# A change to a kernel

A Trainium2 kernel in raw Bass. Each change is traced through the code before it is run; then its result is given, and at the end why.

## The inputs

From the reference program:

~~~python
D_MODEL = 2048
BATCH = 1
SEQ = 256
DEPTH = 1
GRID_W = 64
CTX_LEN = 256
EPS = 1e-6
F32 = jnp.float32
SSD_D_INNER = 2048
SSD_HEADDIM = 64
SSD_HEADS = SSD_D_INNER // SSD_HEADDIM
SSD_GROUPS = 4
SSD_STATE = 128
SSD_CHUNK = 128
SSD_CONV = 5
SSD_GN = SSD_GROUPS * SSD_STATE
SSD_XBC = SSD_D_INNER + 2 * SSD_GN
HY_WIDTH = 2048
HY_ORDER = 2
HY_SHORT = 3
HY_EMB = 33
HY_BANDS = (HY_EMB - 1) // 2
HY_FILTER_HIDDEN = 64
HY_DECAY_TARGET = 1e-2
HY_FAST_DECAY_PCT = 0.3
HY_SLOW_DECAY_PCT = 1.5
N_BRANCH = 2
COL_Z = 0
COL_XBC = COL_Z + SSD_D_INNER
COL_DT = COL_XBC + SSD_XBC
COL_HY = COL_DT + 2 * SSD_HEADS
COL_GATE = COL_HY + (HY_ORDER + 1) * HY_WIDTH
IN_COLS = COL_GATE + N_BRANCH * D_MODEL
MOE_GROUPS = 4
MOE_PER_GROUP = 4
MOE_EXPERTS = MOE_GROUPS * MOE_PER_GROUP
MOE_HIDDEN = 512
MOE_TOPK = 2
kernel_name = 'hybrid_ssd_hyena_hmoe_dit_block'
~~~

The reference program's inputs, by name, type and shape:

~~~text
x: float32 [1, 256, 2048]
c: float32 [1, 2048]
ctx: float32 [1, 256, 2048]
c_ctx: float32 [2048]
ada_w: float32 [1, 2048, 12288]
ada_b: float32 [1, 12288]
norm1_g: float32 [1, 2048]
w_in: float32 [1, 2048, 15424]
ssd_conv_w: float32 [1, 5, 3072]
ssd_conv_b: float32 [1, 3072]
ssd_dt_bias: float32 [1, 2, 32]
ssd_a_log: float32 [1, 2, 32]
ssd_d: float32 [1, 32]
ssd_norm_g: float32 [1, 2048]
w_ssd_out: float32 [1, 2048, 2048]
hy_conv_w: float32 [1, 3, 6144]
hy_conv_b: float32 [1, 6144]
hy_f_w1: float32 [1, 33, 64]
hy_f_b1: float32 [1, 64]
hy_f_freq1: float32 [1, 64]
hy_f_w2: float32 [1, 64, 64]
hy_f_b2: float32 [1, 64]
hy_f_freq2: float32 [1, 64]
hy_f_w3: float32 [1, 64, 8192]
hy_bias: float32 [1, 2, 2048]
w_hy_out: float32 [1, 2048, 2048]
gate_b: float32 [1, 4096]
w_o: float32 [1, 2048, 2048]
norm2_g: float32 [1, 2048]
moe_w_rg: float32 [1, 2048, 4]
moe_b_rg: float32 [1, 4]
moe_w_re: float32 [1, 2048, 16]
moe_b_re: float32 [1, 16]
moe_w_gate: float32 [1, 16, 2048, 512]
moe_w_up: float32 [1, 16, 2048, 512]
moe_w_down: float32 [1, 16, 512, 2048]
final_g: float32 [2048]
~~~

## The kernel

This version passes the check below. Parts that the changes do not touch are left out, as marked.

~~~python
import math
from contextlib import ExitStack
import numpy as np
import concourse.bass as bass
from concourse import mybir
F32 = mybir.dt.float32
F32R = mybir.dt.float32r
ACT = mybir.ActivationFunctionType
ALU = mybir.AluOpType
AX_X = mybir.AxisListType.X
ds = bass.ds
P = 128
D = 2048
L = 256
KT = D // P
TT = L // P
GRID_W = 64
ROWS = L // GRID_W
# ... lines 19 to 34 left out
PADW = GRID_W + 4
XPAD = ROWS * PADW
CPAD = L + 4
# ... lines 38 to 48 left out
def shape_constants():
# ... lines 50 to 57 left out
    decay = np.exp(-t[:, None] * deltas[None, :]).astype(np.float32)
    j = np.arange(P)
    order = [j, j + 1, L - 1 - j, np.where(j == 0, L - 1, L - j)]
    dec = np.stack([decay[o] for o in order], axis=1)
# ... lines 62 to 68 left out
    at = L / 2 - 0.5 - n
# ... lines 70 to 78 left out
    return {"tri": as32(tri.transpose(1, 0, 2)), "feats": as32(feats.T), "decay": as32(dec),
# ... lines 80 to 88 left out
    def at(self, back=0):
# ... lines 90 to 102 left out
class Stream:
# ... lines 104 to 111 left out
    def hi(self, j, a):
        return self.k.w_hi[:, j % HL, :].rearrange("p (a n) -> p a n", a=a)
    def lo(self, j, a):
        return self.k.w_lo[:, j % HL, :].rearrange("p (a n) -> p a n", a=a)
# ... lines 116 to 126 left out
                sp.sem_inc(self.slots_free, 1)
                if j + RAW < per:
                    self.load(sp, j, src(i, j + RAW))
                elif last:
                    self.load(sp, j, following(j + RAW - per))
                else:
                    self.load(sp, j, src(i + 1, j + RAW - per))
        if iters > 1:
            with sp.Fori(0, iters - 1) as i:
                one(i, False)
        one(iters - 1, True)
    def split_hi(self, act, i, per, j):
        self.wait_full(act, i, per, j)
        act.wait_ge(self.w_used, i * per + (j + 1 + self.base))
        act.activation(self.k.w_hi[:, j % HL, :], self.k.raw[:, j % RAW, :], ACT.Copy).then_inc(self.hi_ready, 1)
    def split_lo(self, dve, i, per, j):
        dve.wait_ge(self.hi_ready, i * per + (j + 1 + self.base))
        dve.tensor_tensor(self.k.w_lo[:, j % HL, :], self.k.raw[:, j % RAW, :],
                          self.k.w_hi[:, j % HL, :].bitcast(F32), ALU.subtract).then_inc(self.lo_ready, 1)
def mm3(pe, out, lhs, rhs, start, stop):
    pe.matmul(out, lhs[0], rhs[0], start=start, stop=False)
    pe.matmul(out, lhs[0], rhs[1], start=False, stop=False)
    return pe.matmul(out, lhs[1], rhs[0], start=False, stop=stop)
def build(nc, io, consts):
    ctx = ExitStack()
    with ctx:
        k = Box()
        addr = [(nc.sbuf_base + 63) // 64 * 64]
        end = nc.sbuf_usable_end
        def place(name, shape, dt=F32, at=None):
            size = -(-4 * int(np.prod(shape[1:])) // 32) * 32
            where = addr[0] if at is None else at
            t = nc.alloc_sbuf_tensor_at(name, list(shape), dt, offset=where)
            assert where + size <= end, (name, where + size - end)
            if at is None:
                addr[0] += size
            k.where[name] = (where, where + size)
            return t
        def after(name):
            return k.where[name][1]
        def sem(name):
            return ctx.enter_context(nc.semaphore(name))
        def sems(phase, *names):
            return [sem(f"{phase}_{n}") for n in names]
        k.where = {}
        k.pool_turn = sem("pool_turn")
        k.own = Steps(sem("dve_own"))
        k.psum = [ctx.enter_context(nc.psum_tensor(f"bank{b}", [P, 512], F32)) for b in range(8)]
        k.raw = place("raw", [P, RAW, SUB])
        k.w_hi = place("w_hi", [P, HL, SUB], F32R)
# ... lines 177 to 182 stand in the diff
        k.modc = place("modc", [P, 2, KT, 2])
        k.cpad = place("cpad", [P, KT, 32])
        k.small = place("small", [P, 64])
        k.hmid = place("hmid", [P, L])
        free = addr[0]
        st = Stream(k, sem)
        def vec(name, tile, of=None):
            c = VEC_AT[name] + tile
            return k.vcol[:, c:c + 1] if of is None else k.vcol[of, c:c + 1]
        ada_w = wview(io["ada_w"][0])
        w_in = wview(io["w_in"][0])
        def ada_src(i, j):
            return ada_w[:, j // 2:j // 2 + 1, ds(i * D + (j % 2) * SUB, SUB)]
        def ada_strips(pe, bank, j, w):
            kt = j // 2
            for n in range(2):
                strip = 2 * (j % 2) + n
                mm = pe.matmul(bank[32 * strip:32 * strip + 32, :], k.cpad[:, kt, :], w[:, 0, n * 512:(n + 1) * 512],
                               start=(kt == 0), stop=(kt == KT - 1))
            return mm
        def col_src(w, c0, cols_per_iter, i, j):
            cb, q = j // 4, j % 4
            return w[:, 4 * q:4 * q + 4, ds(i * cols_per_iter + c0 + cb * 256, 256)]
        def row_src(w, c0, cols_per_iter, i, j):
            cb, q = j // 8, j % 8
            return w[:, 2 * q:2 * q + 2, ds(i * cols_per_iter + c0 + cb * 512, 512)]
        def xbc_src(i, j):
            return col_src(w_in, COL_XBC, 512, i, j)
        def z_src(i, j):
            return row_src(w_in, 0, GC, i, j)
        toks = place("p1_toks", [P, 4, D], at=free)
        mrow = place("p1_mrow", [P, 2, 512], at=after("p1_toks"))
        rows = place("p1_rows", [P, VEC_SLOTS, P], at=after("p1_mrow"))
        junk = place("p1_junk", [P, D], at=k.where["h_lo"][0])
        feats = place("p1_feats", [EMB, 2 * L], at=after("p1_rows"))
        fw1 = place("p1_fw1", [EMB, FILT], at=after("p1_feats"))
        fw2 = place("p1_fw2", [P, FILT], at=after("p1_fw1"))
        fvec = place("p1_fvec", [P, 4], at=after("p1_fw2"))
        farg = place("p1_farg", [P, 2, L], at=after("p1_fvec"))
        full = place("p1_full", [P, 4, 512], at=k.where["p1_toks"][0])
        xt = place("p1_xt", [P, KT, 2 * L], at=k.where["w_hi"][0])
        assert after("p1_xt") <= after("w_lo")
        s = Box()
        (s.in_rows, s.in_c, s.in_tok, s.in_small, s.colT, s.cols, s.cact, s.raw_used, s.mrow, s.mT, s.mod, s.act, s.h1mm, s.h1arg, s.hm, s.tokT, s.xt, s.fulls, s.hi, s.lo, s.norm) = sems(
            "p1", "in_rows", "in_c", "in_tok", "in_small", "colT", "cols", "cact", "raw_used", "mrow", "mT", "mod", "act",
            "h1mm", "h1arg", "hm", "tokT", "xt", "fulls", "hi", "lo", "norm")
        ROT = 1.5 * 2.0 ** 23
        with nc.Block() as block:
# ... lines 231 to 251 left out
            def _(pool):
# ... lines 253 to 257 left out
                for half in range(2):
                    rows_ = slice(half * FILT, (half + 1) * FILT)
                    pool.dma_start(fw2[rows_, :], io["hy_f_w2"][0]).then_inc(s.in_small, 16)
                    for n, name in enumerate(["hy_f_b1", "hy_f_freq1", "hy_f_b2", "hy_f_freq2"]):
# ... lines 262 to 264 left out
            def _(pe):
# ... lines 266 to 301 left out
                for half in range(2):
                    rows_ = slice(half * FILT, (half + 1) * FILT)
# ... lines 304 to 312 left out
            def _(act):
                own = Steps(s.act)
                act.wait_ge(s.cols, 2)
# ... lines 316 to 335 left out
                for kt in range(KT):
                    for v in range(2):
                        ins = act.activation(k.h_hi[:, v, kt, :], xt[:, kt, v * L:(v + 1) * L], ACT.Identity,
                                             bias=k.modc[:, 0, kt, v:v + 1], scale=k.modc[:, 1, kt, v:v + 1])
                    ins.then_inc(s.hi, 1)
            @block.vector
            def _(dve):
                own = k.own
                dve.memset(k.cpad[:], 0.0).then_inc(s.cols, 1)
                dve.wait_ge(s.colT, 1)
                dve.tensor_copy(k.vcol[:, 0:2 * KT], k.psum[4][:, 0:2 * KT]).then_inc(s.cols, 1)
# ... lines 347 to 349 left out
                def sine_argument(bank, b, freq):
                    own.own(dve, dve.tensor_scalar(farg[:, 0, :], bank[:, 0:L], fvec[:, b:b + 1],
# ... lines 352 to 373 left out
                dve.tensor_copy(k.vcol[:, 0:VEC_N], k.psum[4][:, 0:VEC_N]).then_inc(s.cols, 1)
# ... lines 375 to 392 left out
                dve.wait_ge(s.cols, 3)
                dve.wait_ge(s.xt, KT)
                def modulated(kt):
                    if kt >= 4:
                        dve.wait_ge(s.lo, kt - 3)
# ... lines 398 to 402 left out
                for kt in range(KT):
# ... lines 404 to 406 left out
                    dve.wait_ge(s.hi, kt + 1)
                    dve.tensor_tensor(k.h_lo[:, :, kt, :], full[:, kt % 4, :].rearrange("p (v n) -> p v n", v=2),
                                      k.h_hi[:, :, kt, :].bitcast(F32), ALU.subtract).then_inc(s.lo, 1)
# ... lines 410 to 414 left out
        pad = place("p2_pad", [P, 2, XPAD + CPAD], at=after("wdt"))
        acc = place("p2_acc", [P, 2, CH_XC], at=after("p2_pad"))
        s = Box()
        (s.padded, s.conved, s.silud, s.turned, s.tok_copied, s.zeroed,
         s.wdt) = sems(
            "p2", "padded", "conved", "silud", "turned", "tok_copied", "zeroed", "wdt")
        with nc.Block() as block:
# ... lines 422 to 427 left out
            def _(pool):
                pool.memset(pad[:], 0.0).then_inc(s.zeroed, 1)
            @block.tensor
            def _(pe):
                pe.sem_inc(st.w_used, HL)
                pe.sem_inc(s.turned, 4)
                def project(i, p, both):
                    pe.wait_ge(s.padded, i * 4 + 2 * p + 2)
                    n = 512 if both else L
                    for q in range(4):
                        j = 4 * p + q
                        pe.wait_ge(st.lo_ready, i * 8 + j + 1 + st.base)
                        for c in range(2):
                            for kk in range(4):
                                kt = 4 * q + kk
                                w = (st.hi(j, 4)[:, kk, c * P:(c + 1) * P], st.lo(j, 4)[:, kk, c * P:(c + 1) * P])
                                h = ((k.h_hi[:, :, kt, :], k.h_lo[:, :, kt, :]) if both else
                                     (k.h_hi[:, 0, kt, :], k.h_lo[:, 0, kt, :]))
                                mm = mm3(pe, k.psum[2 * p + c][:, 0:n], w, h, kt == 0, kt == KT - 1)
                        mm.then_inc(st.w_used, 1)
                def turn(i, p):
                    pe.wait_ge(s.silud, i * 4 + 2 * p + 4)
                    pe.wait_ge(s.tok_copied, i * 4 + 2 * p + 2)
                    for c in range(2):
# ... lines 452 to 454 left out
                        tr.then_inc(s.turned, 1)
# ... lines 456 to 467 left out
            def _(act):
                act.sem_inc(s.padded, 4)
                act.sem_inc(s.silud, 2)
                act.wait_ge(s.zeroed, 1)
                def copy_out(i, p, both):
                    act.wait_ge(st.w_used, i * 8 + 4 * p + 4 + HL + st.base)
                    act.wait_ge(s.conved, i * 4 + 2 * p + 2)
                    for c in range(2):
                        x = pad[:, c, 0:XPAD].rearrange("p (r n) -> p r n", r=ROWS)[:, :, 2:2 + GRID_W]
                        ins = act.activation(x, k.psum[2 * p + c][:, 0:L].rearrange("p (r n) -> p r n", r=ROWS),
                                             ACT.Copy)
                        if both:
                            ins = act.activation(pad[:, c, XPAD + 2:XPAD + 2 + L], k.psum[2 * p + c][:, L:2 * L],
                                                 ACT.Copy)
                        ins.then_inc(s.padded, 1)
                def silu(i, p, both):
                    act.wait_ge(s.conved, i * 4 + 2 * p + 4)
                    if both:
                        act.wait_ge(s.turned, i * 4 + 2 * p + 2)
                    for c in range(2):
                        dst = k.xbc_act[:, 2 * p + c, :] if both else k.ct[:, 2 * p + c, :]
                        x = acc[:, c, 0:XPAD].rearrange("p (r n) -> p r n", r=ROWS)[:, :, 0:GRID_W]
# ... lines 490 to 517 left out
            def _(dve):
                own = k.own
                dve.sem_inc(s.conved, 2)
                dve.sem_inc(s.tok_copied, 4)
                def conv(i, p, both):
                    dve.wait_ge(s.padded, i * 4 + 2 * p + 6)
# ... lines 524 to 528 left out
                    for c in range(2):
                        own.inc(dve.tensor_scalar(acc[:, c, 0:n], pad[:, c, 0:n], w(VEC_AT["ssd_conv_w"], c),
                                                  w(VEC_AT["ssd_conv_b"], c), ALU.mult, ALU.add))
                    for tap in range(1, CONV):
                        for c in range(2):
                            dve.wait_ge(own.sem, own.at(1))
                            ins = dve.scalar_tensor_tensor(
                                out=acc[:, c, 0:n], in0=pad[:, c, tap:tap + n],
# ... lines 537 to 540 left out
                    dve.sem_inc(s.conved, 2)
                def tokens(i, p):
                    for c in range(2):
                        dve.wait_ge(s.turned, i * 4 + 2 * p + c + 5)
# ... lines 545 to 567 left out
        ch, cl = k.where["h_hi"][0] + 4 * KT * L, k.where["h_lo"][0] + 4 * KT * L
# ... lines 569 to 574 left out
        hi0, lo0 = k.where["w_hi"][0], k.where["w_lo"][0]
# ... lines 576 to 590 left out
        u4 = place("p3_u", [P, 4, 256], at=k.where["p3_xw"][0])
        arow = place("p3_arow", [P, 512], at=k.where["wdt"][0])
# ... lines 593 to 603 left out
        with nc.Block() as block:
# ... lines 605 to 631 left out
            def _(pe):
                pe.wait_ge(s.dt_lo, 1)
                w = (wdt_hi.rearrange("p (kt n) -> p kt n", n=64), wdt_lo.rearrange("p (kt n) -> p kt n", n=64))
                for t in range(4):
                    src, half = t // TT, t % TT
                    for kt in range(KT):
                        h = (k.h_hi[:, src, kt, half * P:(half + 1) * P], k.h_lo[:, src, kt, half * P:(half + 1) * P])
# ... lines 639 to 644 left out
                def total(n, d, *terms):
                    for m, (table, t) in enumerate(terms):
# ... lines 647 to 660 left out
                for d, (first, second) in enumerate(((3, 2), (2, 3))):
# ... lines 662 to 664 left out
                with pe.Fori(0, GROUPS) as g:
                    def ada(part):
                        if part == 0:
                            pe.wait_ge(s.ada_row, g + 1)
                        for j in range(4 * part, 4 * part + 4):
# ... lines 670 to 688 left out
                    for bank, c, state in ((5, 0, h0[:, 0, :]), (6, 0, hin[:, 1, :]), (7, 1, hin[:, 0, :]),
                                           (1, 1, h0[:, 1, :])):
                        mm = pe.matmul(k.psum[bank][:], cgt[:, c * P:(c + 1) * P], state, start=True, stop=True)
# ... lines 692 to 899 left out
        (z.gate, z.yz, z.sq, z.ms, z.root, z.scaled, z.turned, z.full, z.hi, z.lo, z.sig, z.kept, z.kept0) = sems(
            "p4", "gate", "yz", "sq", "ms", "root", "scaled", "turned", "full", "hi", "lo", "sig", "kept", "kept0")
# ... lines 902 to 912 left out
        def hy_src(j):
            i, part, b = j // 24, j % 24 // 8, j % 8
            return w_in[:, 4 * (b % 4):4 * (b % 4) + 4, ds(i * 512 + COL_HY + part * D + (b // 4) * 256, 256)]
# ... lines 916 to 929 left out
        def gated_projection(phase, half, src, following):
# ... lines 931 to 935 left out
            with nc.Block() as block:
# ... lines 937 to 940 left out
                def _(pe):
                    with pe.Fori(0, 8) as i:
                        for j in range(8):
# ... lines 944 to 948 left out
                            for c in range(2):
                                for kk in range(4):
                                    kt = 4 * (j % 4) + kk
                                    a = ((k.h_hi[:, 0, kt, :], k.h_lo[:, 0, kt, :]) if j < 4 else
                                         (k.ys_hi[:, kt, :], k.ys_lo[:, kt, :]))
                                    cols = slice(c * P, (c + 1) * P)
                                    mm = mm3(pe, k.psum[2 * (j // 4) + c][:, 0:L],
                                             (st.hi(j, 4)[:, kk, cols], st.lo(j, 4)[:, kk, cols]), a,
# ... lines 957 to 967 left out
                                    ins = act.activation(
                                        g[:, c, :], k.psum[c][:, 0:L], ACT.Sigmoid,
                                        bias=k.vcol[:, ds(i * 2 + (VEC_AT["gate_b"] + half * KT + c), 1)])
                                ins.then_inc(s.gated, 1)
                @block.vector
                def _(dve):
                    own = k.own
                    dve.sem_inc(s.merged, 1)
                    def merge(i):
                        dve.wait_ge(s.gated, i + 2)
                        dve.wait_ge(st.w_used, i * 8 + 8 + HL + st.base)
                        for c in range(2):
                            dst = (k.merged[:, ds(i * 2 + c, 1), :] if half == 0 else
                                   prod[:, c:c + 1, :])
                            ins = dve.tensor_tensor(dst, k.psum[2 + c][:, 0:L].unsqueeze(1), g[:, c:c + 1, :], ALU.mult)
                        if half == 0:
                            ins.then_inc(s.merged, 1)
                        else:
                            own.own(dve, ins)
                            m = k.merged[:, ds(i * 2, 2), :]
                            dve.tensor_tensor(m, m, prod[:], ALU.add).then_inc(s.merged, 1)
                    for j in range(8):
                        st.split_lo(dve, 0, 8, j)
                    with dve.Fori(1, 8) as i:
                        own.enter(i, half, 1)
                        for j in range(4):
                            st.split_lo(dve, i, 8, j)
                        merge(i - 1)
                        for j in range(4, 8):
                            st.split_lo(dve, i, 8, j)
                        own.leave(8)
                    merge(7)
            st.done += 64
            st.base += 64
        fwd = place("p6_fwd", [P, 4, P], at=ch)
        spec = place("p6_spec", [P, 4, P], at=after("p6_fwd"))
        idft = place("p6_idft", [P, 4, L], at=after("p6_spec"))
        decay = place("p6_decay", [P, 4, 512], at=after("p6_idft"))
        assert after("p6_decay") <= ch + 4 * KT * L
        brow = place("p6_brow", [1, 512], at=k.where["tri"][0] + 4 * P)
        w3 = place("p6_w3", [P, 512], at=k.where["cpad"][0])
        pad = place("p6_pad", [P, 2, XPAD], at=low)
        v = place("p6_v", [P, 4, L], at=after("p6_pad"))
        x1 = place("p6_x1", [P, 4, L], at=after("p6_v"))
        x2 = place("p6_x2", [P, 4, L], at=after("p6_x1"))
        fold = place("p6_fold", [P, 4, 2, P], at=after("p6_x2"))
        tok = place("p6_tok", [P, 2, 512], at=after("p6_fold"))
# ... lines 1015 to 1024 stand in the diff
        LEAD = (CONV - HY_SHORT) // 2
        NB = 31
        def lanes(i):
            return 6 if i < 4 else 7
        with nc.Block() as block:
            @block.sync
            def _(sp):
                st.feed(sp, 1, 192, branch_src, st.lo_ready, lambda j: hyo_src(0, j))
            @block.gpsimd
            def _(pool):
                pool.wait_ge(z.lo, GROUPS)
                pool.memset(pad[:], 0.0).then_inc(s.zeroed, 1)
                def load_filter(n):
                    if n:
                        pool.wait_ge(s.bfly, n)
                    o = n % 2
                    cols = slice((n // 2) * 512, (n // 2) * 512 + 512)
                    for b in range(2):
                        pool.dma_start(w3[b * FILT:(b + 1) * FILT, :], w3_d[:, o, b, cols]).then_inc(s.w3, 16)
                    pool.dma_start(brow[:], io["hy_bias"][0, o:o + 1, cols]).then_inc(s.w3, 16)
                def load_decay(i):
                    pool.dma_start(decay[:], consts["decay"][:, :, i * 512:(i + 1) * 512]).then_inc(s.decay, 16)
                def fold_v(i):
                    pool.wait_ge(s.conved, 6 * i + 2)
                    if i:
                        pool.wait_ge(s.turned, 2 * i)
                    pool.tensor_tensor(fold[:, :, 0, :], v[:, :, 0:P], v[:, :, 255:127:-1], ALU.add)
                    pool.tensor_tensor(fold[:, :, 1, :], v[:, :, 0:P], v[:, :, 255:127:-1],
                                       ALU.subtract).then_inc(s.folded, 1)
                def fold_z(i):
                    pool.wait_ge(s.z2, i + 1)
                    pool.wait_ge(s.turned, 2 * i + 1)
                    pool.tensor_tensor(fold[:, :, 0, :], x1[:, :, 0:P], x1[:, :, 255:127:-1], ALU.add)
                    pool.tensor_tensor(fold[:, :, 1, :], x1[:, :, 0:P], x1[:, :, 255:127:-1],
                                       ALU.subtract).then_inc(s.folded, 1)
                def absolute_sum(n):
                    pool.wait_ge(s.nabs, n + 1)
                    pool.tensor_tensor(ktab[:, 0:2, :], ktab[:, 0:2, :], ktab[:, 2:4, :], ALU.add).then_inc(s.pool, 1)
                    pool.wait_ge(s.pool, n + 1)
                    pool.tensor_tensor(ktab[:, 0, :], ktab[:, 0, :], ktab[:, 1, :], ALU.add).then_inc(s.nadd, 1)
                load_filter(0)
                load_decay(0)
                pool.dma_start(fwd[:], consts["fwd"]).then_inc(s.tables, 16)
                pool.dma_start(spec[:], consts["spec"]).then_inc(s.tables, 16)
                pool.dma_start(idft[:], consts["idft"]).then_inc(s.tables, 16)
                for i in range(5):
                    if i:
# ... lines 1072 to 1082 left out
            def _(pe):
                def z_round(i):
                    if i >= 2:
                        pe.wait_ge(z.gate, i - 1)
                    for j in range(8):
                        n = 8 * i + j
                        pe.wait_ge(st.lo_ready, n + 1 + st.base)
                        for kk in range(2):
                            kt = 2 * j + kk
                            for t in range(TT):
                                tok_ = slice(t * P, (t + 1) * P)
                                mm = mm3(pe, k.psum[4 * (i % 2) + t][:], (k.h_hi[:, 0, kt, tok_], k.h_lo[:, 0, kt, tok_]),
                                         (st.hi(n, 2)[:, kk, :], st.lo(n, 2)[:, kk, :]), kt == 0, kt == KT - 1)
                        mm.then_inc(st.w_used, 1)
                def z_turn(i):
                    pe.wait_ge(z.scaled, i + 1)
                    if i:
                        pe.wait_ge(z.full, i)
                    for c in range(4):
                        for t in range(TT):
                            tr = pe.transpose(k.psum[2 + c // 2][:, (c % 2) * L + t * P:(c % 2) * L + (t + 1) * P],
                                              gz[:, t, c * P:(c + 1) * P], k.ident)
                    tr.then_inc(z.turned, 1)
                def quarter(n, q, banks, a):
                    pe.wait_ge(st.lo_ready, n + 1 + st.base)
                    for c in range(2):
                        for kk in range(4):
                            kt = 4 * q + kk
                            cols = slice(c * P, (c + 1) * P)
                            mm = mm3(pe, k.psum[banks + c][:, 0:L],
                                     (st.hi(n, 4)[:, kk, cols], st.lo(n, 4)[:, kk, cols]),
                                     (a[0][:, kt, :], a[1][:, kt, :]), kt == 0, kt == KT - 1)
                    mm.then_inc(st.w_used, 1)
                def out_slab(n):
                    b, q = out_step(n)
                    if b < 2 and q == 0:
                        pe.wait_ge(z.gate, GROUPS)
                    if b == 2 and q == 0:
                        pe.wait_ge(z.kept0, 1)
                    if b > 2 and q == 0:
                        pe.wait_ge(z.kept, b - 2)
                    if b < 2:
                        pe.wait_ge(z.lo, q + 1)
                    quarter(OUT0 + n, q, 4 + 2 * (b % 2), (k.ys_hi, k.ys_lo))
                z_round(0)
                for i in range(1, GROUPS):
                    z_round(i)
                    z_turn(i - 1)
                pe.wait_ge(z.gate, GROUPS - 1)
                for q in range(4):
                    quarter(GATE0 + q, q, 0, (k.h_hi[:, 0], k.h_lo[:, 0]))
                for n in range(32):
                    out_slab(n)
                    if n == 2:
                        z_turn(GROUPS - 1)
                pe.wait_ge(z.sig, 1)
# ... lines 1139 to 1150 stand in the diff
                                         (st.hi(j, 4)[:, kk, cols], st.lo(j, 4)[:, kk, cols]),
                                         (k.h_hi[:, 0, kt, :], k.h_lo[:, 0, kt, :]), kt == 0, kt == KT - 1)
                        mm.then_inc(st.w_used, 1)
                def filters(n):
                    if n == 0:
                        pe.wait_ge(z.kept, 7)
                    pe.wait_ge(s.w3, 48 * n + 48)
                    if n:
                        pe.wait_ge(s.prod, n)
                    for m in range(4):
                        if m >= 2:
                            pe.wait_ge(s.hmul, 4 * n + m - 1)
                        f = slice((m % 2) * FILT, (m % 2 + 1) * FILT)
                        pe.matmul(k.psum[6 + m % 2][:], k.hmid[f, (m // 2) * P:(m // 2 + 1) * P], w3[f, :],
                                  start=True, stop=True).then_inc(s.hgen, 1)
                def norms(n):
                    pe.wait_ge(s.nadd, n + 1)
                    pe.matmul(k.psum[6][0:1, :], k.ones[:, 0:1], ktab[:, 0, :], start=True, stop=True)
                    for c in range(4):
                        mm = pe.matmul(k.psum[7][:, c:c + 1], ktab[:, 0, c * P:(c + 1) * P], k.ones[:, 0:1],
                                       start=True, stop=True)
                    mm.then_inc(s.nsum, 1)
                def spectrum(n):
                    pe.wait_ge(s.bfly, n + 1)
                    for m in range(4):
                        if m >= 2:
                            pe.wait_ge(s.kcopy, 4 * n + m - 1)
                        pe.matmul(k.psum[6 + m % 2][:], spec[:, m, :], hs[:, m, :], start=True,
                                  stop=True).then_inc(s.kmm, 1)
                def turn(n):
                    pe.wait_ge(s.folded, n + 1)
                    if n % 2 == 0 and n:
                        pe.wait_ge(s.full, n // 2)
                    for part in range(2):
                        for c in range(4):
                            tr = pe.transpose(k.psum[4 + part][:, c * P:(c + 1) * P], fold[:, c, part, :], k.ident)
                    tr.then_inc(s.turned, 1)
                def forward(n):
                    pe.wait_ge(s.tcopied, n + 1)
                    pe.wait_ge(s.kcopy, 4 * n + 4)
                    for m in range(4):
                        mm = pe.matmul(k.psum[4 + m][:], fwd[:, m, :], tok[:, m // 2, :], start=True, stop=True)
                    mm.then_inc(s.umm, 1)
                def inverse(n):
                    pe.wait_ge(s.prod, n + 1)
                    for c in range(4):
                        for f in range(4):
                            mm = pe.matmul(k.psum[4 + c // 2][:, (c % 2) * L:(c % 2 + 1) * L],
# ... lines 1199 to 1224 left out
            def _(act):
                def gate(i):
                    act.wait_ge(st.w_used, 8 * i + 8 + HL + st.base)
                    if i:
                        act.wait_ge(z.turned, i)
# ... lines 1230 to 1241 left out
                def z_highs(i):
                    act.wait_ge(z.full, i + 1)
                    act.activation(k.ys_hi[:, 4 * i:4 * i + 4, :], full4[:], ACT.Copy).then_inc(z.hi, 1)
# ... lines 1245 to 1274 left out
                act.wait_ge(s.zeroed, 1)
                def copy_out(b):
                    act.wait_ge(st.w_used, HY0 + 4 * b + 4 + HL + st.base)
                    if b < 24:
                        if b:
                            act.wait_ge(s.conved, b)
                        for c in range(2):
                            dst = pad[:, c, :].rearrange("p (r n) -> p r n", r=ROWS)[:, :, 2:2 + GRID_W]
                            ins = act.activation(dst, k.psum[2 * (b % 2) + c][:, 0:L]
                                                 .rearrange("p (r n) -> p r n", r=ROWS), ACT.Copy)
                    else:
                        g = b - 24
                        act.wait_ge(s.folded, 7)
# ... lines 1288 to 1293 left out
                    ins.then_inc(s.padded, 1)
# ... lines 1295 to 1301 left out
                def keep_turned(n):
                    act.wait_ge(s.turned, n + 1)
                    if n:
                        act.wait_ge(s.prod, n)
                    for part in range(2):
                        ins = act.activation(tok[:, part, :], k.psum[4 + part][:], ACT.Copy)
                    ins.then_inc(s.tcopied, 1)
                def highs(i):
                    act.wait_ge(s.full, i + 1)
                    act.activation(k.ys_hi[:, 4 * i:4 * i + 4, :], x2[:], ACT.Copy).then_inc(s.hi, 1)
# ... lines 1312 to 1337 left out
            def _(dve):
                own = k.own
                def gated(i):
                    dve.wait_ge(z.gate, i + 1)
                    dve.tensor_tensor(gz[:], gz[:], k.y[:, :, i * GC:(i + 1) * GC], ALU.mult).then_inc(z.yz, 1)
                def norm(i):
                    dve.wait_ge(z.sq, i * 2 + 2)
                    dve.tensor_scalar(nrm[:, 2:4], nrm[:, 0:2], 1.0 / GC, EPS, ALU.mult, ALU.add).then_inc(z.ms, 1)
                    dve.wait_ge(z.root, i + 1)
                    own.own(dve, dve.reciprocal(nrm[:, 6:8], nrm[:, 4:6]))
                    for t in range(TT):
                        ins = dve.tensor_scalar(gz[:, t, :], gz[:, t, :], nrm[:, 6 + t:7 + t], None, ALU.mult)
                    ins.then_inc(z.scaled, 1)
                def z_lows(i):
                    dve.wait_ge(z.turned, i + 1)
                    if i:
                        dve.wait_ge(z.lo, i)
                    for c in range(4):
                        ins = dve.tensor_scalar(full4[:, c, :], k.psum[2 + c // 2][:, (c % 2) * L:(c % 2) * L + L],
                                                vec("ssd_norm_g", 4 * i + c), None, ALU.mult)
                    ins.then_inc(z.full, 1)
                    dve.wait_ge(z.hi, i + 1)
                    dve.tensor_tensor(k.ys_lo[:, 4 * i:4 * i + 4, :], full4[:],
                                      k.ys_hi[:, 4 * i:4 * i + 4, :].bitcast(F32), ALU.subtract).then_inc(z.lo, 1)
                def first_out():
                    dve.wait_ge(z.sig, 1)
                    dve.wait_ge(st.w_used, OUT0 + 7 + HL + st.base)
                    for c in range(2):
                        ins = dve.tensor_tensor(k.merged[:, c, :], k.merged[:, c, :], k.psum[4 + c][:, 0:L], ALU.mult)
                    ins.then_inc(z.kept0, 1)
                for n in range(HY0):
                    st.split_lo(dve, 0, 192, n)
                    i = n // 8
                    if n <= 38:
                        if 2 <= i and n % 8 == 1:
                            z_lows(i - 2)
                        if i and n % 8 == 3:
                            gated(i - 1)
                        if i and n % 8 == 5:
                            norm(i - 1)
                    if n == 41:
                        z_lows(GROUPS - 1)
                    if n == 45:
                        first_out()
                def splits(b):
                    for q in range(4):
                        st.split_lo(dve, 0, 192, HY0 + 4 * b + q)
                def rows_of(a):
                    return a.rearrange("p (r n) -> p r n", r=ROWS)
# ... lines 1387 to 1392 stand in the diff
                        dve.wait_ge(s.folded, 2 * i)
                    if i and part == 2:
                        dve.wait_ge(s.hi, i)
                    tile = i * 4 + part * KT + 2 * half
                    dst = (v, x1, x2)[part]
                    def w(name, c, tap=0):
                        col = VEC_AT[name] + tile + c + tap * 3 * KT
                        return k.vcol[:, col:col + 1]
                    def tap(c, t):
                        return rows_of(pad[:, c, :])[:, :, LEAD + t:LEAD + t + GRID_W]
                    out = [rows_of(dst[:, 2 * half + c, :]) for c in range(2)]
                    for c in range(2):
                        own.inc(dve.tensor_scalar(out[c], tap(c, 0), w("hy_conv_w", c), w("hy_conv_b", c),
                                                  ALU.mult, ALU.add))
                    for t in (1, 2):
                        for c in range(2):
                            dve.wait_ge(own.sem, own.at(1 if t == 1 else 1 - c))
                            ins = dve.scalar_tensor_tensor(out=out[c], in0=tap(c, t), scalar=w("hy_conv_w", c, t),
                                                           in1=out[c], op0=ALU.mult, op1=ALU.add)
                            if t == 1:
                                own.inc(ins)
                    ins.then_inc(s.conved, 1)
                def merge(g):
                    dve.wait_ge(s.padded, 24 + g + 1)
                    m = k.merged[:, 2 * g + 2:2 * g + 4, :]
                    dve.tensor_tensor(m, m, v[:, 2 * (g % 2):2 * (g % 2) + 2, :], ALU.mult).then_inc(s.merged, 1)
                def decayed(n):
                    if n % 2 == 0:
                        dve.wait_ge(s.decay, 16 * (n // 2) + 16)
                    if n:
                        dve.wait_ge(s.vmm, n)
                    for m in range(4):
                        dve.wait_ge(s.hgen, 4 * n + m + 1)
                        dve.tensor_tensor(hs[:, m, :], k.psum[6 + m % 2][:], decay[:, m, :],
                                          ALU.mult).then_inc(s.hmul, 1)
                def inv_norm(n, c):
                    at = 40 + 4 * (n % 2) + c
                    return k.small[:, at:at + 1]
                def taps(n):
                    dve.wait_ge(s.nsum, n + 1)
                    own.inc(dve.tensor_tensor(brow[:], brow[:], k.psum[6][0:1, :], ALU.mult))
                    at = 40 + 4 * (n % 2)
                    own.inc(dve.reciprocal(k.small[:, at:at + 4], k.psum[7][:, 0:4]))
                    dve.wait_ge(own.sem, own.at())
                    own.own(dve, dve.tensor_tensor(hs[0:1, 0, :], hs[0:1, 0, :], brow[:], ALU.add))
                    own.inc(dve.tensor_tensor(ktab[:, 0:2, :], hs[:, 0::2, :], hs[:, 1::2, :], ALU.add))
                    own.own(dve, dve.tensor_tensor(ktab[:, 2:4, :], hs[:, 0::2, :], hs[:, 1::2, :], ALU.subtract))
                    dve.tensor_tensor(hs[:, 0::3, :], ktab[:, 0::2, :], ktab[:, 1::2, :], ALU.add)
# ... lines 1441 to 1474 left out
                def lows(i):
                    dve.wait_ge(s.hi, i + 1)
# ... lines 1477 to 1511 left out
        hh = k.where["h_hi"][0]
# ... lines 1513 to 1520 left out
        (s.in_b, s.hi, s.lo, s.read) = sems(
            "p9", "in_b", "hi", "lo", "read")
        with nc.Block() as block:
# ... lines 1524 to 1527 left out
            def _(pool):
                for n, dst in enumerate((gt1, sh2, sc2, gt2)):
# ... lines 1530 to 1534 left out
            def _(pe):
                with pe.Fori(0, 4) as i:
                    pe.wait_ge(s.read, i + 1)
                    for j in range(8):
                        pe.wait_ge(st.lo_ready, i * 8 + j + 1 + st.base)
                        pe.wait_ge(s.lo, j + 1)
                        for kk in range(2):
                            kt = 2 * j + kk
                            for t in range(TT):
                                tok = slice(t * P, (t + 1) * P)
                                mm = mm3(pe, k.psum[t][:], (k.ys_hi[:, kt, tok], k.ys_lo[:, kt, tok]),
                                         (st.hi(j, 2)[:, kk, :], st.lo(j, 2)[:, kk, :]), kt == 0, kt == KT - 1)
                        mm.then_inc(st.w_used, 1)
            @block.scalar
            def _(act):
                for j in range(8):
                    act.activation(k.ys_hi[:, 2 * j:2 * j + 2, :], k.merged[:, 2 * j:2 * j + 2, :],
                                   ACT.Copy).then_inc(s.hi, 1)
# ... lines 1553 to 1557 left out
            def _(dve):
                own = k.own
                dve.sem_inc(s.read, 1)
                def residual(i):
# ... lines 1562 to 1566 left out
                    for t in range(TT):
                        cols = k.x[:, t, ds(i * 512, 512)]
                        ins = dve.tensor_tensor(cols, cols, tmp9[:, t, :], ALU.add)
                    own.own(dve, ins)
                for j in range(8):
                    dve.wait_ge(s.hi, j + 1)
                    tiles = slice(2 * j, 2 * j + 2)
                    dve.tensor_tensor(k.ys_lo[:, tiles, :], k.merged[:, tiles, :],
                                      k.ys_hi[:, tiles, :].bitcast(F32), ALU.subtract).then_inc(s.lo, 1)
# ... lines 1576 to 1589 left out
        assert after("h2") <= k.where["h_lo"][0] + 4 * 2 * KT * L
# ... lines 1591 to 1597 left out
        assert after("p10_br") <= after("lt_hi") and after("lt_lo") <= k.where["gt2"][0]
# ... lines 1599 to 1603 left out
        r = place("router", [P, TT, 96], at=k.where["cpad"][0])
# ... lines 1605 to 1608 left out
        k.macc = place("macc", [P, TT, D], at=k.where["h2"][0])
        squares = place("squares", [P, TT, D], at=hh)
        lout = place("lout", [P, D], at=k.where["ys_hi"][0])
        fin = place("fin", [P, D], at=k.where["ys_lo"][0])
# ... lines 1613 to 1615 left out
        (s.in_r, s.norm, s.h2, s.turned, s.full, s.hi, s.lo, s.logits, s.pri, s.ract, s.first,
         s.picks, s.picked, s.lt_hi, s.lt_lo, s.back, s.weights) = sems(
            "p10", "in_r", "norm", "h2", "turned", "full", "hi", "lo", "logits", "pri", "ract",
            "first", "picks", "picked", "lt_hi", "lt_lo", "back", "weights")
        (s.silud, s.hid, s.hidt, s.hidt_hi, s.hidt_lo, s.summed, s.lread, s.spread,
         s.added) = sems(
            "p11", "silud", "hid", "hidt", "hidt_hi", "hidt_lo", "summed", "lread",
# ... lines 1623 to 1649 left out
        with nc.Block() as block:
# ... lines 1651 to 1663 left out
            def _(pool):
# ... lines 1665 to 1674 left out
                pool.wait_ge(s.summed, 2 * PER)
                pool.dma_start(fin[:], io["final_g"][0].partition_broadcast(P)).then_inc(s.in_r, 16)
            @block.tensor
            def _(pe):
# ... lines 1679 to 1686 left out
                for kt in range(KT):
# ... lines 1688 to 1691 left out
                    tr.then_inc(s.turned, 1)
# ... lines 1693 to 1713 left out
                tr.then_inc(s.turned, 1)
# ... lines 1715 to 1720 left out
                def acts(e, kt, t):
                    if e < PER:
                        tok = slice(t * P, (t + 1) * P)
                        return k.ys_hi[:, kt, tok], k.ys_lo[:, kt, tok]
                    col = slice((e // PER - 1) * P, e // PER * P)
                    return lt_hi[:, kt, col], lt_lo[:, kt, col]
                def project(e, slab, q, bank):
                    n = slab(e, q)
                    pe.wait_ge(st.lo_ready, n + 1 + st.base)
                    for kk in range(2):
                        kt = 2 * q + kk
                        for t in range(tiles_of(e)):
                            mm = mm3(pe, k.psum[bank + t][:], acts(e, kt, t),
                                     (st.hi(n, 2)[:, kk, :], st.lo(n, 2)[:, kk, :]), kt == 0, kt == KT - 1)
# ... lines 1735 to 1741 left out
                def down(e, half):
                    if e < PER:
                        if e or half:
                            pe.wait_ge(s.summed, 2 * e + half)
                    elif e == PER and half == 0:
                        pe.wait_ge(s.summed, 2 * PER)
# ... lines 1748 to 1750 left out
                    for ft in range(4):
                        n = down_slab(e, half, ft)
                        pe.wait_ge(st.lo_ready, n + 1 + st.base)
                        for c in range(2):
                            w = (st.hi(n, 1)[:, 0, c * 512:(c + 1) * 512], st.lo(n, 1)[:, 0, c * 512:(c + 1) * 512])
                            if e < PER:
                                for t in range(TT):
                                    tok = slice(t * P, (t + 1) * P)
# ... lines 1759 to 1798 left out
            def _(act):
# ... lines 1800 to 1803 left out
                for kt in range(KT):
                    act.wait_ge(s.full, kt + 1)
                    act.activation(k.ys_hi[:, kt, :], full[:, kt % 4, :], ACT.Copy).then_inc(s.hi, 1)
# ... lines 1807 to 1859 left out
            def _(dve):
# ... lines 1861 to 1873 left out
                for kt in range(KT):
                    dve.wait_ge(s.turned, kt + 1)
                    if kt >= 4:
                        dve.wait_ge(s.logits, kt - 3)
                        dve.wait_ge(s.lo, kt - 3)
                    dve.tensor_copy(full[:, kt % 4, :], k.psum[kt % 4][:, 0:L]).then_inc(s.full, 1)
                    dve.wait_ge(s.hi, kt + 1)
                    dve.tensor_tensor(k.ys_lo[:, kt, :], full[:, kt % 4, :], k.ys_hi[:, kt, :].bitcast(F32),
                                      ALU.subtract).then_inc(s.lo, 1)
# ... lines 1883 to 1966 left out
                dve.wait_ge(s.turned, KT + 1)
# ... lines 1968 to 1979 left out
                def hidden_lo(e):
                    dve.wait_ge(s.hidt_hi, e + 1)
                    for t in range(tiles_of(e)):
                        tok = slice(t * P, (t + 1) * P)
# ... lines 1984 to 1986 left out
                def add_up(e, half):
                    dve.wait_ge(st.w_used, down_slab(e, half, 3) + 1 + HL + st.base)
                    if e:
                        dve.wait_ge(s.summed, 2 * e + half - 1)
                    for c in range(2):
                        for t in range(TT):
                            cols = k.macc[:, t, (2 * half + c) * 512:(2 * half + c + 1) * 512]
                            if e:
                                ins = dve.tensor_tensor(cols, k.psum[4 + 2 * c + t][:], cols, ALU.add)
                            else:
                                ins = dve.tensor_copy(cols, k.psum[4 + 2 * c + t][:])
                    ins.then_inc(s.summed, 1)
# ... lines 1999 to 2005 left out
                def add_spread(q, n):
                    for t in range(TT):
                        step = q * 8 + 2 * n + t
                        dve.wait_ge(s.spread, step + 1)
                        if n == 0 and t == 0:
                            dve.wait_ge(s.added, 8 * q) if q else dve.wait_ge(s.summed, 2 * PER)
                        cols = k.macc[:, t, n * 512:(n + 1) * 512]
                        dve.tensor_tensor(cols, k.psum[1 + 2 * t][:], cols, ALU.add).then_inc(s.added, 1)
# ... lines 2014 to 2079 left out
~~~

## The check

Each version is built for the chip and then run in the instruction-level simulator with its race detector on. The run must end, and the outputs must be finite and agree with the reference within bounds. A version can fail by a data race, a semaphore race, a deadlock, NaN or inf, wrong values, a read of memory that it has not written, or a refusal by the build. The simulator fills memory that was never written with NaN and refuses most reads of bytes that still belong to an earlier tile. The race detector takes semaphore waits and drains, with what follows from them, as order. Queue order serves between TensorE's matmuls and transposes, except in the row-tile case below; on another engine it does not order a compute instruction's write after an earlier compute instruction's read, whatever the distance. It also counts as data races, when nothing orders them, two engines on one PSUM bank and 32-partition quadrant, reads included; two matmuls from different row tiles of one tiling mode into one bank and quadrant; and two Pool instructions in which different Q7 cores both read or both write the same 16 partitions, the cores being counted from each operand's start partition. A wait on an engine's compute instruction covers its earlier compute instructions. Most reads of SBUF or PSUM bytes last written under another tensor's name are refused, padding included.

## Change 1, to the kernel above

~~~diff
--- before.py
+++ after.py
@@ -177,6 +177,7 @@
         k.w_lo = place("w_lo", [P, HL, SUB], F32R)
         k.h_hi = place("h_hi", [P, 2, KT, L], F32R)
         k.h_lo = place("h_lo", [P, 2, KT, L], F32R)
+        h_both = place("h_both", [P, 2, 2, KT, L], F32R, at=k.where["h_hi"][0])
         k.tri = place("tri", [P, 6, P])
         k.ident, k.upper, k.lower, k.below, k.above, k.ones = (k.tri[:, n, :] for n in range(6))
         k.vcol = place("vcol", [P, VEC_SLOTS * P])
@@ -1015,10 +1016,10 @@
         hs = place("p6_hs", [P, 4, 512], at=after("p6_tok"))
         ktab = place("p6_ktab", [P, 4, 512], at=after("p6_hs"))
         s = Box()
-        (s.zeroed, s.tables, s.w3, s.decay, s.padded, s.conved, s.folded, s.turned,
+        (s.zeroed, s.tables, s.w3, s.decay, s.padded, s.summed, s.conved, s.folded, s.turned,
          s.tcopied, s.hgen, s.hmul, s.nabs, s.nadd, s.nsum, s.bfly, s.kmm, s.kcopy, s.umm, s.prod, s.vmm,
          s.z2, s.full, s.hi, s.merged, s.pool) = sems(
-            "p6", "zeroed", "tables", "w3", "decay", "padded", "conved", "folded",
+            "p6", "zeroed", "tables", "w3", "decay", "padded", "summed", "conved", "folded",
             "turned", "tcopied", "hgen", "hmul", "nabs", "nadd", "nsum", "bfly", "kmm", "kcopy", "umm", "prod",
             "vmm", "z2", "full", "hi", "merged", "pool")
         w3_d = io["hy_f_w3"][0].rearrange("f (o b n) -> f o b n", o=2, b=2)
@@ -1139,12 +1140,22 @@
                 pe.wait_ge(s.tables, 48)
                 def project(b):
                     if b >= 2:
+                        pe.wait_ge(s.summed, min(b - 1, 24))
+                    if b > 25:
                         pe.wait_ge(s.padded, b - 1)
                     for q in range(4):
                         j = HY0 + 4 * b + q
                         pe.wait_ge(st.lo_ready, j + 1 + st.base)
                         for c in range(2):
-                            for kk in range(4):
+                            bank = k.psum[2 * (b % 2) + c]
+                            for kk in range(4 if b < 24 else 0):
+                                kt = 4 * q + kk
+                                cols = slice(c * P, (c + 1) * P)
+                                mm = pe.matmul(bank[:], st.hi(j, 4)[:, kk, cols], h_both[:, :, 0, kt, :],
+                                               start=(kt == 0), stop=False)
+                                mm = pe.matmul(bank[:, 0:L], st.lo(j, 4)[:, kk, cols], k.h_hi[:, 0, kt, :],
+                                               start=False, stop=(kt == KT - 1))
+                            for kk in range(0 if b < 24 else 4):
                                 kt = 4 * q + kk
                                 cols = slice(c * P, (c + 1) * P)
                                 mm = mm3(pe, k.psum[2 * (b % 2) + c][:, 0:L],
@@ -1387,6 +1398,11 @@
                 def conv(b):
                     i, part, half = b // 6, b % 6 // 2, b % 2
                     dve.wait_ge(s.padded, b + 1)
+                    for c in range(2):
+                        x = rows_of(pad[:, c, :])[:, :, 2:2 + GRID_W]
+                        ins = dve.tensor_tensor(x, x, rows_of(k.psum[2 * (b % 2) + c][:, L:2 * L]), ALU.add)
+                    ins.then_inc(s.summed, 1)
+                    dve.wait_ge(s.summed, b + 1)
                     if i and part == 0:
                         dve.wait_ge(s.folded, 2 * i - 1)
                     if i and part == 1:
~~~

### Trace

1. The hunks, in order.
- Hunk 1 adds `h_both`, F32R `[P, 2, 2, KT, L]`, placed at the address of `h_hi`. It spans `h_hi` and `h_lo`.
- Hunk 2 adds the semaphore `p6_summed`.
- Hunk 3 alters `project(b)` on TensorE. It adds a wait on `s.summed` and keeps the `s.padded` wait only for b > 25. For b < 24, `mm3` becomes two matmuls: one 512 wide into `bank[:]` with moving operand `h_both[:, :, 0, kt, :]`, one 256 wide into `bank[:, 0:L]`. Banks 0 to 3.
- Hunk 4 alters `conv(b)` on VectorE. Two adds of `psum[2*(b%2)+c][:, L:2L]` go into the interior of `pad`, followed by an increment of and a wait on `s.summed`.

2. Does `h_both` fit, and what does it address? `h_hi` holds 2·16·256·4 = 32768 bytes per partition, a multiple of 32, so `h_lo` starts right after it. `h_both` takes 65536 bytes and ends where `h_lo` ends. With `at` given, `addr[0]` does not move, so no later tensor shifts. Index `[:, a, 0, kt, :]` has element offset a·8192 + kt·256. For a = 0 these are the bytes of `h_hi[:, 0, kt, :]`, and for a = 1 those of `h_lo[:, 0, kt, :]`. The reused halves `ch` and `cl` start 16384 bytes into each tensor, and index 0 on the third dim stays below them.

3. Is the wide matmul legal? The moving operand is `[128, 2, 256]`, 512 columns, the maximum. The output `bank[:]` is 512 fp32, exactly one bank. The outer step is 8192 elements. The Trainium skill, "SBUF — State Buffer", states that a step of 32768 overflows the 16-bit field and that later dims must stay inside the row. Here 8192 + 15·256 + 256 = 12288 lies inside the row of 16384. Both operands are F32R, as declared for `w_hi` and `h_both`. The operand is legal.

4. Who writes those bytes, and under which name? The printed writers of the latent half are in phase 1:
`act.activation(k.h_hi[:, v, kt, :], xt[:, kt, v * L:(v + 1) * L], ACT.Identity, ...)` and
`dve.tensor_tensor(k.h_lo[:, :, kt, :], ...)`.
Both write under the names `h_hi` and `h_lo`. The diff does not touch these writers, and its only use of `h_both` is the read in `project`. Since the name is new, no omitted line of the old kernel can write through it. The first read is b = 0, q = 0, c = 0, kk = 0: `h_both[:, :, 0, 0, :]`, bytes 0 to 1023 of `h_hi` and bytes 0 to 1023 of `h_lo`. These were last written under other tensors' names, and the check states that such a read is refused. This happens on every schedule, at the first new matmul.

5. Does anything fail before that read? At b = 0 neither `b >= 2` nor `b > 25` holds. Before `project` TensorE waits on `z.sig` and `s.tables` ≥ 48, then on `st.lo_ready`, all unchanged. The new VectorE adds need `s.padded` ≥ 1, which comes from `copy_out(0)`, which waits on `st.w_used` ≥ HY0 + 4 + HL + base, raised by the matmuls of `project(0)`. So no added instruction can run ahead of the read in step 4.

6. Would the sums be right? At kt = 0 `start=True` writes all 512 columns and sets their bits. The narrow matmul, `start=False`, adds w_lo·h_hi onto columns 0 to 255. At kt = 1 to 15 both add. Columns 0:256 end as hi·hi + lo·hi and columns 256:512 as hi·lo, the three terms of `mm3`. The Trainium skill, "PSUM — Partial Sum Buffer", states that the last-matmul flag has no observable effect on hardware, so there `stop` on the narrow matmul alone loses nothing. There is one start per bank per b. `mm.then_inc(st.w_used, 1)` lands on the last narrow matmul for b < 24, since the second loop has `range(0)`. For b ≥ 24 the first loop is empty and `mm3` runs as before. The arithmetic holds.

7. Were the upper halves of banks 0 to 3 free for the wide write at b = 0 and 1? `z_turn` uses all of banks 2 and 3, and `z_lows(3)` reads them at n = 41 on VectorE, ending in `z.full` and `z.lo`. TensorE waits `z.lo` ≥ q + 1 up to 4 in `out_slab`, so bank 2 and 3 reads are done. For banks 0 and 1, `z_round(2)` output is covered by `pe.wait_ge(z.gate, GROUPS - 1)` and the gate quarters by `z.sig`. The ScalarE readers themselves are left out.

8. Bank reuse for b ≥ 2. `project(2)` rewrites banks 0 and 1 and waits `s.summed` ≥ 1, raised by the second add of `conv(0)`. That add follows `s.padded` ≥ 1, so the ScalarE copy is covered too. At b = 12 the wait is 11, met by `conv(10)`, which has the same parity. At b = 24 it is 23 (`conv(22)`), and at b = 25 it is 24 (`conv(23)`). At b = 26 it is 24 plus `s.padded` ≥ 25, which is `copy_out(24)`. `s.summed` tops out at 24 if `conv` runs for b = 0 to 23, matching `min(b - 1, 24)`. The reuse is ordered.

9. Can ScalarE and VectorE meet on a bank? `conv(b)` reads banks only after `s.padded` ≥ b + 1. `copy_out(b + 1)` waits `s.conved` ≥ b + 1 where b + 1 < 24, and for every b it uses the other pair. `copy_out(b + 2)` follows `project(b + 2)`, which follows `s.summed` ≥ b + 1. TensorE meanwhile writes the other parity. No overlap results.

10. The adds and their neighbours. Each has one PSUM input, which is allowed, and shapes `[P, 4, 64]` on all three operands. The write to `pad` follows ScalarE's write through `s.padded`. It follows the tap reads of `conv(b - 1)` through `copy_out(b)`'s wait on `s.conved` ≥ b. The wait on `s.summed` ≥ b + 1 sits on the c = 1 add and covers c = 0 before the taps read `pad`. Only VectorE increments `s.summed`, one step per call.

11. Deadlock? `project(b)` formerly needed `copy_out(b - 2)` and now needs the start of `conv(b - 2)`. A cycle would arise if VectorE placed work before `conv(b - 2)` that depends on `project(b)`. The call orders on both engines are left out. Such a cycle could only stall at b ≥ 2, after the read of step 4.

12. Weighing. Space, operand legality, accumulation and the semaphore counts all close. A deadlock is unproven and would come later. The read of `h_both` at b = 0, kt = 0, of bytes last written as `h_hi` and `h_lo`, is certain and comes first. The forecast is a refused read of memory that belongs to another tensor.

Verdict before the run: it reads memory that it has not written, or goes out of bounds (chance of passing: 6 in 100).

### Result

The version read memory that it had not written, or went out of bounds.

~~~text
RuntimeError: Attempt to read data for sbuf tensor h_both_54 (id: 11) accessed memory that's potentially conflicting with
  - h_hi_52 (line 159, 
~~~

## Trying a fix

Step 4 found this fault. The cut message names `h_both` as reader and `h_hi_52` as first conflicting tensor; `h_lo` is likely next in the missing part. The repair needs one owner: `h_both` allocated, `k.h_hi` and `k.h_lo` as its views, addresses kept.

~~~diff
--- before.py
+++ after.py
@@ -176,7 +176,9 @@
         k.w_hi = place("w_hi", [P, HL, SUB], F32R)
         k.w_lo = place("w_lo", [P, HL, SUB], F32R)
-        k.h_hi = place("h_hi", [P, 2, KT, L], F32R)
-        k.h_lo = place("h_lo", [P, 2, KT, L], F32R)
-        h_both = place("h_both", [P, 2, 2, KT, L], F32R, at=k.where["h_hi"][0])
+        h_both = place("h_both", [P, 2, 2, KT, L], F32R)
+        k.h_hi, k.h_lo = (h_both[:, n, :, :, :] for n in range(2))
+        both0, both1 = k.where["h_both"]
+        k.where["h_hi"] = (both0, both0 + 4 * 2 * KT * L)
+        k.where["h_lo"] = (both0 + 4 * 2 * KT * L, both1)
         k.tri = place("tri", [P, 6, P])
         k.ident, k.upper, k.lower, k.below, k.above, k.ones = (k.tri[:, n, :] for n in range(6))
~~~

Phase 1 now writes the same bytes as `h_both`, so the wide read finds its own name. The total stays 65536 bytes, and the two `k.where` entries keep `ch`, `cl` and later placements where they were. Risks are a left-out line that needs a tensor handle rather than a view, a check that takes the strided read as one span over the tensors in `ch`, and the unproven call order of step 11. A pass is more likely than not. Chance of passing: 75 in 100.

The patched version passed the check.

The run confirms that the wide read is accepted once `k.h_hi` and `k.h_lo` are views of `h_both`, and that no later fault showed in the simulator (the patched version was not run on a chip). The patch only quiets the check: bytes, addresses, instructions and waits stay as they were. It gives up no overlap and no part of the change.

## Why change 1 failed

The rule comes from the check: most reads of bytes last written under another tensor's name are refused, whatever the bytes hold. Before the change, `project` read its moving operand only as `k.h_hi` and `k.h_lo`, the names under which phase 1 had written it, so the rule was kept.

Only the checker objects, by the code: the bytes read are the intended `h_hi` and `h_lo` values, written phases earlier and already read by TensorE (not run on a chip).

The trace in hindsight. Step 4 decided it, and step 12 weighed it rightly.

Steps 7, 8 and 11 rested partly on left-out lines: the ScalarE readers of banks 0 and 1, the range over which `conv` is called, and the call orders. The patched version differs only in the allocation and keeps the same matmuls, adds and waits, so its pass settles those doubts for the simulator: no bank race, no shortfall in `s.summed`, no deadlock. It also bears out steps 3 and 6 on legality and sums. The failing message, as printed, does not confirm b = 0 as the place.

To carry over. When a change reads live bytes through a new tensor placed over them with `at=`, check under which name those bytes were last written. The simulator refuses most such reads unless the last writers and the reader are views of one tensor.
